# A change to a kernel

A Trainium2 kernel in raw Bass. Each change is traced through the code before it is run; then its result is given, and at the end why.

## The inputs

From the reference program:

~~~python
D_MODEL = 1024
BATCH = 1
SEQ = 2048
DEPTH = 1
A_HEADS = 4
A_DK = 128
A_DV = 128
A_QK = A_HEADS * A_DK
A_WIDTH = A_HEADS * A_DV
CHUNK = 64
B_HEADS = 8
B_KV_HEADS = 2
B_HEAD_DIM = 64
B_GROUP = B_HEADS // B_KV_HEADS
B_WIDTH = B_HEADS * B_HEAD_DIM
B_KV = B_KV_HEADS * B_HEAD_DIM
WINDOW = 128
BLOCK = 128
MIX_WIDTH = A_WIDTH + B_WIDTH
D_FF = -(-8 * D_MODEL // (3 * 256)) * 256
EPS = 1e-6
IN_SIZES = (A_QK, A_QK, A_WIDTH, A_WIDTH, B_WIDTH, B_KV, B_KV)
IN_COLS = sum(IN_SIZES)
SPLITS = tuple(int(s) for s in np.cumsum(IN_SIZES)[:-1])
kernel_name = 'hymba_hgrn2_swa_sink_alibi_block'
_drawn_inputs = setup_inputs
def setup_inputs(seed: int = 0) -> dict:
    key = jax.random.key(seed)
    ks = jax.random.split(key, 13)
    f32 = jnp.float32
    nrm = lambda k, shape, scale: jax.random.normal(k, shape, f32) * scale
    return {
        'x': jax.random.normal(ks[0], (BATCH, SEQ, D_MODEL), f32),
        'ln1_g': 1.0 + nrm(ks[1], (DEPTH, D_MODEL), 0.02),
        'w_in': nrm(ks[2], (DEPTH, D_MODEL, IN_COLS), D_MODEL ** -0.5),
        'lb_logits': nrm(ks[3], (DEPTH + 1, A_QK), 0.1),
        'hgrn_norm_g': 1.0 + nrm(ks[4], (DEPTH, A_WIDTH), 0.02),
        'attn_sinks': nrm(ks[5], (DEPTH, B_HEADS), 0.5),
        'attn_norm_g': 1.0 + nrm(ks[6], (DEPTH, B_WIDTH), 0.02),
        'w_out': nrm(ks[7], (DEPTH, MIX_WIDTH, D_MODEL), MIX_WIDTH ** -0.5),
        'ln2_g': 1.0 + nrm(ks[8], (DEPTH, D_MODEL), 0.02),
        'w_gate': nrm(ks[9], (DEPTH, D_MODEL, D_FF), D_MODEL ** -0.5),
        'w_up': nrm(ks[10], (DEPTH, D_MODEL, D_FF), D_MODEL ** -0.5),
        'w_down': nrm(ks[11], (DEPTH, D_FF, D_MODEL), D_FF ** -0.5),
        'final_g': 1.0 + nrm(ks[12], (D_MODEL,), 0.02),
    }
def setup_inputs(seed=0):
    import zlib
    import numpy as np
    out = dict(_drawn_inputs(seed))
    spreads = {}
    factors = {'lb_logits': 8.0,
     'hgrn_norm_g': 8.0,
     'attn_sinks': 3.336,
     'attn_norm_g': 4.602,
     'ln2_g': 4.975,
     'final_g': 2.888}
    for name, (base, spread) in spreads.items():
        noise = np.random.default_rng([zlib.crc32(name.encode()), seed]).standard_normal(out[name].shape)
        drawn = base * np.exp(spread * noise) if base else spread * noise
        out[name] = __import__('jax').numpy.asarray(drawn.astype(out[name].dtype))
    for name, factor in factors.items():
        out[name] = (out[name] * factor).astype(out[name].dtype)
    return out
~~~

## The kernel

This version passes the check below. Parts that the changes do not touch are left out, as marked.

~~~python
from contextlib import ExitStack
import concourse.bass as bass
from concourse import mybir
F32 = mybir.dt.float32
F32R = mybir.dt.float32r
I32 = mybir.dt.int32
ALU = mybir.AluOpType
ACT = mybir.ActivationFunctionType
AX_X = mybir.AxisListType.X
P = 128
T = 512
TB = T // P
CHUNK = 64
# ... lines 14 to 16 left out
PAIRS = 4
# ... lines 18 to 22 left out
Q_SLOT = (2, 3, 8, 13)
# ... lines 24 to 26 left out
A_UNITS = 4
A_KS = ((0, 1), (4, 5), (6, 7), (2, 3))
# ... lines 29 to 38 stand in the diff
    if slot == 1:
        return 2688
    if slot in Q_SLOT:
        return 2048 + P * Q_SLOT.index(slot)
    a, part = head_part(slot)
    return (512, 0, 1024, 1536)[part] + P * a
def head_part(slot):
    for a, first in enumerate(F_SLOT):
        if 0 <= slot - first < 4:
            return a, slot - first
    return None, None
def head_at(slot, offset):
    return F_SLOT.index(slot - offset) if slot - offset in F_SLOT else None
def step_at(slot, first):
    return slot - first if 0 <= slot - first < STEPS else None
def is_first(n):
    return isinstance(n, int) and n == 0
def block_program(nc, x, ln1_g, w_in, lb_logits, hgrn_norm_g, attn_sinks, attn_norm_g, w_out, ln2_g,
                  w_gate, w_up, w_down, final_g, out):
    S, D = x.shape[1], x.shape[2]
    FF = w_gate.shape[2]
    NSB = S // T
    KD = D // P
    KF = FF // P
    CS = D // P
    assert S % T == 0 and KD == 8 and KF % 2 == 0 and TB == CS // 2
    DOWN_PARTS = [min(8, KF - k) for k in range(0, KF, 8)]
    ND = len(DOWN_PARTS)
# ... lines 67 to 75 left out
    x_t = x.rearrange("o (n p) d -> (o n) p d", p=P)
# ... lines 77 to 83 left out
    with ExitStack() as ctx:
        def sb(name, shape, dt=F32):
            return ctx.enter_context(nc.sbuf_tensor(name, shape, dt))
        def sem(name):
            return ctx.enter_context(nc.semaphore(name))
        def sems(name, n):
            return [sem(f"{name}{i}") for i in range(n)]
# ... lines 91 to 96 left out
        xs = [sb(f"xs{i}", [P, D]) for i in range(2)]
        os_ = [sb(f"os{i}", [P, D]) for i in range(2)]
# ... lines 99 to 101 left out
        g1row = sb("g1row", [P, D])
# ... lines 103 to 107 left out
        ones = sb("ones", [P, CHUNK])
# ... lines 109 to 114 left out
        epst = sb("epst", [P, 1])
        zero = sb("zero", [P, 1])
        xss = sb("xss", [P, 1]); xnrm = sb("xnrm", [P, 1]); xrn = sb("xrn", [P, 1])
        nrm = sb("nrm", [P, TB]); rnrm = sb("rnrm", [P, TB])
# ... lines 119 to 135 left out
        forget, key, cuminv, gateq, ivT, iv, sqo = (
# ... lines 137 to 139 left out
        cum = [tile(f"cum{i}") for i in range(2)]
        qdec = [tile(f"qdec{i}") for i in range(2)]
        gate = [tile(f"gate{i}") for i in range(2)]
        qT = [tile(f"qT{i}") for i in range(PAIRS)]
        pr = [tile(f"pr{i}") for i in range(2)]
        pT = [tile(f"pT{i}") for i in range(2)]
# ... lines 146 to 151 stand in the diff
        factors = os_[1][:, 0:T]
# ... lines 153 to 158 stand in the diff
        s_ini3 = sem("s_ini3")
# ... lines 160 to 165 stand in the diff
        s_lo = sems("s_lo", 2)
        s_group = sem("s_group")
        s_dpart = sem("s_dpart")
        s_xss = sem("s_xss")
        s_xroot = sem("s_xroot")
        s_xr = sem("s_xr")
        s_xn = sem("s_xn")
        s_ptr0 = sem("s_ptr0")
        s_xh = sems("s_xh", 4)
        s_xtr = sem("s_xtr")
        s_xT = sem("s_xT")
        s_nsum = sem("s_nsum")
        s_root = sem("s_root")
        s_rroot = sem("s_rroot")
        s_fac = sem("s_fac")
        s_nmul = sem("s_nmul")
# ... lines 182 to 202 left out
        s_pT = sem("s_pT")
# ... lines 204 to 209 stand in the diff
        s_smul = sem("s_smul")
# ... lines 211 to 219 left out
        s_cum = sem("s_cum")
        s_inv = sem("s_inv")
        s_key0 = sem("s_key0")
        s_key = sem("s_key")
# ... lines 224 to 239 left out
        s_asum = sem("s_asum")
# ... lines 241 to 249 left out
        s_gate = sems("s_gate", 2)
        s_up = sems("s_up", 2)
        s_silu = sems("s_silu", 2)
        s_prod = sems("s_prod", 2)
        s_ahi = sems("s_ahi", 2)
        s_alo = sems("s_alo", 2)
# ... lines 256 to 262 stand in the diff
        INI = 14
        block = ctx.enter_context(nc.Block())
        def wait_group_read(eng, it, slot):
            a, part = head_part(slot)
# ... lines 267 to 270 left out
            elif slot in Q_SLOT:
                eng.wait_ge(s_q, it * PAIRS + Q_SLOT.index(slot) + 1)
# ... lines 273 to 283 left out
        def _(sp):
            sp.dma_start(g1row[:, :], ln1_g[0, :].partition_broadcast(P)).then_inc(s_g1, 16)
            def load(it, s, k, src, nb=8, dst=None):
# ... lines 287 to 296 stand in the diff
                else:
                    sp.wait_ge(s_ptr0, it * 2 * TB + 2 * TB)
                sp.dma_start(xh[b], x_half[bass.ds(it * TB + b, 1), half:half + 1, :, :].rearrange("o h p d -> (o h p) d")
                             ).then_inc(s_xh[b], 16)
# ... lines 301 to 307 stand in the diff
                             allow_slow_non_contiguous=True).then_inc(s_par, 16)
            sp.dma_start(gf[:, :], final_g.rearrange("(k p) -> p k", p=P),
                         allow_slow_non_contiguous=True).then_inc(s_par, 16)
            for l in range(2):
                sp.dma_start(lbl[:, l, :], lb_logits[l, :].rearrange("(k p) -> p k", p=P),
                             allow_slow_non_contiguous=True).then_inc(s_par, 16)
# ... lines 314 to 321 stand in the diff
                    load_in(it, (n,))
                    if n >= IN_GROUPS - TB:
                        load_half(it, 0, n - (IN_GROUPS - TB))
                for n in range(OUT_A, OUT_B):
                    k0 = A_KS[n - OUT_A][0]
                    load(it, n % 2, n // 2, w_out_k[:, k0:k0 + 2, 0:4 * P],
                         dst=raw[n % 2][:, :, :].rearrange("p (k c) n -> p k (c n)", k=2))
# ... lines 329 to 332 left out
                with sp.Fori(0, KF) as j:
                    load(it, 0, j + FFN0 // 2, w_gate_k[:, :, bass.ds(j * P, P)])
                    load(it, 1, j + FFN0 // 2, w_up_k[:, :, bass.ds(j * P, P)])
# ... lines 336 to 342 stand in the diff
                        load(it, m % 2, cc * ND + DOWN0 // 2 + m // 2,
                             w_down_k[:, k0:k0 + nb, bass.ds(cc * 2 * P + half * P, P)], nb)
# ... lines 345 to 348 left out
        def _(pe):
            mm, tr = nc.tensor.matmul, nc.tensor.transpose
# ... lines 351 to 354 left out
            def spread(bank, factors, done):
                for b in range(TB):
                    last = mm(bank[:, b * P:(b + 1) * P], factors[:, b:b + 1].broadcast_to([P, P]), ident[:, :],
                              start=True, stop=True)
# ... lines 359 to 367 stand in the diff
                for half in range(2):
                    if not is_first(it * 2 * TB + 2 * b):
                        pe.wait_ge(s_xulo, it * 2 * TB + 2 * b - 1 + half)
                    for c in range(4):
                        k = 4 * half + c
                        last = tr(X[2 + half][:, c * P:(c + 1) * P], xs[1][:, k * P:(k + 1) * P], ident[:, :])
                    last.then_inc(s_ptr0, 1)
# ... lines 375 to 386 left out
            def out_a(it, n, kks):
                unit = OUT_A + n
                for kk in kks:
# ... lines 390 to 392 left out
                    else:
                        pe.wait_ge(s_yblo, it * PAIRS + k - HEADS + 1)
# ... lines 395 to 397 left out
                if kks[-1] == 1:
# ... lines 399 to 404 stand in the diff
            def scores(it, i):
# ... lines 406 to 408 left out
                if b == 0:
                    pe.wait_ge(s_q, it * PAIRS + p + 1)
# ... lines 411 to 485 left out
                last.then_inc(s_o, 1)
# ... lines 487 to 493 stand in the diff
            def x_turn(it, j):
# ... lines 495 to 500 left out
                for c in range(4):
                    last = tr(X[0][:, c * P:(c + 1) * P], xh[b][:, c * P:(c + 1) * P], ident[:, :])
                last.then_inc(s_xtr, 1)
# ... lines 504 to 520 stand in the diff
                for slot in range(first, end):
                    if slot < IN_GROUPS:
                        group(it, slot)
                    elif slot == OUT_A:
                        for s in (19, 20, 21):
                            wait_group_read(pe, it, s)
                        pe.wait_ge(s_oT, it * PAIRS + PAIRS)
# ... lines 528 to 534 left out
                    if a is not None:
                        head_mul(it, a)
# ... lines 537 to 547 stand in the diff
                    for begin, step in ((SCORE, scores), (P_TURN, p_turn), (PV, pv)):
                        i = step_at(slot, begin)
                        if i is not None:
                            step(it, i)
                    for offset, step in ((V_TURN, iv_turn), (KEYS, keys), (UPDATE, update), (OUTPUT, output),
                                         (NORM_SUM, head_sum)):
                        a = head_at(slot, offset)
                        if a is not None:
                            step(it, a)
# ... lines 557 to 566 stand in the diff
                for c, bank in zip(range(4, CS), (1, 2, 3, 0)):
                    n = OUT_B + c - 4
                    if bank == 1:
                        pe.wait_ge(s_yb, it * PAIRS + PAIRS)
# ... lines 571 to 576 left out
            def ffn_group(it, jj, n):
                pe.wait_ge(s_lo[n % 2], it * UH + FFN0 // 2 + 2 * jj + n // 2 + 1)
                for k in range(KD):
                    if is_first(jj) and n == 0:
                        pe.wait_ge(s_ulo, it * KD + k + 1)
                    last = product(M[n][:, :], n % 2, uhi[:, k, :], ulo[:, k, :], k, k == 0, k == KD - 1)
                last.then_inc(s_group, 1)
            def body(it, final):
                slots(it, SPLIT, SLOTS)
                out_b(it)
                for n in range(4):
# ... lines 588 to 594 stand in the diff
                with pe.Fori(1, KF // 2) as jj:
                    for n in range(4):
# ... lines 597 to 609 stand in the diff
                                               k == 0, k == KF - 1)
                            last.then_inc(s_dpart, 1)
                            if m == PREP_PART and not final:
                                prep(it + 1, cc)
# ... lines 614 to 623 stand in the diff
                    prep(0, b)
# ... lines 625 to 627 left out
        def _(act):
            A = nc.scalar.activation
            act.sem_inc(s_osa, 1)
            for q in s_out:
                act.sem_inc(q, 16)
            act.wait_ge(s_ini, INI)
# ... lines 634 to 644 stand in the diff
                if part == 0:
                    if a:
                        act.wait_ge(s_ktr, it * HEADS + a)
                    A(forget[:, :], bank, ACT.Tanh, scale=0.5).then_inc(s_tf, 1)
                if part == 1:
                    if a:
                        act.wait_ge(s_qdec, it * HEADS + a)
                    A(gateq[:, :], bank, ACT.Tanh, scale=0.5).then_inc(s_tq, 1)
                if part == 2:
                    if a:
                        act.wait_ge(s_ivtr, it * HEADS + a)
                    A(ivT[:, :], bank, ACT.Copy).then_inc(s_iv, 1)
                if part == 3:
                    if a >= 2:
                        act.wait_ge(s_yalo, it * HEADS + a - 1)
                    A(gate[a % 2][:, :], bank, ACT.Tanh, scale=0.5).then_inc(s_tg, 1)
# ... lines 661 to 686 left out
            def scores(it, i):
# ... lines 688 to 691 left out
                for par in range(2):
                    half = pr[w][:, par * 256:(par + 1) * 256]
                    A(half, half, ACT.Exp, scale=0.125, bias=nm[:, w, par:par + 1],
                      accum_out=rs[:, w, par:par + 1])
# ... lines 696 to 701 left out
            def pv(it, i):
                if i % TB == TB - 1:
                    p = i // TB
                    act.wait_ge(s_oT, it * PAIRS + p + 1)
                    A(qT[p][:, :], oT[p][:, :], ACT.Square).then_inc(s_osq, 1)
            def x_turn(it, j):
                half, b = divmod(j, TB)
                act.wait_ge(s_xtr, it * 2 * TB + j + 1)
                A(h[:, 4 * half:4 * half + 4, b * P:(b + 1) * P],
                  X[0][:, :].rearrange("p (c t) -> p c t", c=4), ACT.Copy).then_inc(s_xT, 1)
# ... lines 712 to 722 stand in the diff
                act.dma_start(out_t[bass.ds(it * TB + b, 1), :, :].rearrange("o p d -> (o p) d"),
                              os_[b % 2][:, :]).then_inc(s_out[b % 2], 16)
            def slots(it, first, end, former=None):
                for slot in range(first, end):
# ... lines 727 to 730 left out
                    bank = M[slot % 3][:, :]
                    if slot < IN_GROUPS:
# ... lines 733 to 743 stand in the diff
                        head_group(it, a, part, bank)
                    a = head_at(slot, NORM_MUL)
# ... lines 746 to 750 left out
                    if slot == SWA_SUM:
                        act.wait_ge(s_ssum, it + 1)
                        A(snrm[:, :], X[1][:, 0:TB], ACT.Sqrt, scale=1.0 / (PAIRS * P),
                          bias=epst[:, 0:1]).then_inc(s_sroot, 1)
                    if slot == SWA_MUL:
                        for p in range(PAIRS):
                            act.wait_ge(s_yb, it * PAIRS + p + 1)
                            A(yhi[:, HEADS + p, :], oT[p][:, :], ACT.Copy).then_inc(s_ybhi, 1)
# ... lines 759 to 766 left out
                    if former is not None:
# ... lines 768 to 774 stand in the diff
            def out_b(it):
                wait_unit_used(act, it, OUT_B + 1)
                make_hi(it, (OUT_B + 1) % 2, (OUT_B + 1) // 2)
                for c in range(CS):
# ... lines 779 to 782 left out
                    act.wait_ge(s_h, it * KD + c + 1)
# ... lines 784 to 797 left out
            def body(it, final):
# ... lines 799 to 812 left out
                            silu(it, jj, m // 2)
# ... lines 814 to 819 stand in the diff
                    slots(it + 1, 0, SPLIT, it)
                else:
                    with act.Fori(0, CS // 2 - 1) as cc:
                        down_his(it, cc, range(2, 2 * ND + 2))
# ... lines 824 to 838 stand in the diff
                slots(0, 0, SPLIT)
            over_superblocks(act, prologue, body)
        @block.vector
        def _(dve):
# ... lines 843 to 845 left out
            def parameters():
# ... lines 847 to 856 left out
                V.tensor_tensor(lbs[:, 2, :], lbs[:, 0, :], f_mul[:, :], ALU.mult).then_inc(s_ini2, 1)
                dve.wait_ge(s_ini2, 6)
                V.tensor_scalar(f_mul[:, :], lbs[:, 2, :], -0.5, 0.5, ALU.mult, ALU.add).then_inc(s_ini2, 1)
                V.tensor_scalar(f_add[:, :], lbs[:, 2, :], 0.5, 0.5, ALU.mult, ALU.add).then_inc(s_ini2, 1)
                V.tensor_scalar(ga[:, :], ga[:, :], 0.5, None, ALU.mult).then_inc(s_ini2, 1)
                V.tensor_scalar(nsinks[:, :], sinks[:, :], -1.0, None, ALU.mult).then_inc(s_ini2, 1)
                V.tensor_copy(causal[:, :].bitcast(I32), causal[:, :]).then_inc(s_ini2, 1)
                dve.wait_ge(s_ini2, 11)
            def make_lo(it, s, k, nb=8):
# ... lines 866 to 876 stand in the diff
                for half in range(2):
                    n = it * 2 * TB + 2 * b + half + 1
                    uh, ul = (u[:, 4 * half:4 * half + 4, columns] for u in (uhi, ulo))
                    xT = X[2 + half][:, :].rearrange("p (c t) -> p c t", c=4)
                    dve.wait_ge(s_ptr0, n)
                    V.tensor_scalar(uh, xT, 1.0, None, ALU.mult).then_inc(s_xuhi, 1)
                    dve.wait_ge(s_xuhi, n)
                    V.tensor_tensor(ul, xT, uh.bitcast(F32), ALU.subtract).then_inc(s_xulo, 1)
# ... lines 885 to 916 left out
            def head_group(it, a, part, bank):
                n = it * HEADS + a
                w = a % 2
                if part == 0:
                    dve.wait_ge(s_tf, n + 1)
                    V.tensor_scalar(forget[:, :], forget[:, :], f_mul[:, a:a + 1], f_add[:, a:a + 1],
                                    ALU.mult, ALU.add).then_inc(s_f, 1)
                    dve.wait_ge(s_f, n + 1)
                    if a >= 2:
                        dve.wait_ge(s_kst, n - 1)
                    for c in range(NCH):
# ... lines 928 to 937 stand in the diff
                                           op0=ALU.add, op1=ALU.mult).then_inc(s_qs, 1)
                    dve.wait_ge(s_qs, n + 1)
                    if a >= 2:
# ... lines 941 to 946 stand in the diff
                                           op0=ALU.add, op1=ALU.mult).then_inc(s_gs, 1)
# ... lines 948 to 979 left out
            def head_sum(it, a):
# ... lines 981 to 984 left out
                V.reciprocal(hrnrm[:, :], hnrm[:, :]).then_inc(s_arr, 1)
            def head_mul(it, a):
# ... lines 987 to 989 left out
                V.tensor_tensor(gate[a % 2][:, :], gate[a % 2][:, :], X[3][:, :], ALU.mult).then_inc(s_ya, 1)
            def head_lo(it, a):
                dve.wait_ge(s_yahi, it * HEADS + a + 1)
                V.tensor_tensor(ylo[:, a, :], gate[a % 2][:, :], yhi[:, a, :].bitcast(F32),
# ... lines 994 to 1010 stand in the diff
                    if i is not None:
# ... lines 1012 to 1019 left out
                    bank = M[slot % 3][:, :]
                    if slot == 0:
                        dve.wait_ge(s_group, it * GROUPS + 1)
                        dve.wait_ge(s_kcar, it + 1)
                        for g in range(KV):
# ... lines 1025 to 1033 stand in the diff
                    if slot == SWA_MUL:
                        dve.wait_ge(s_smul, it + 1)
                        for p in range(PAIRS):
                            dve.wait_ge(s_osq, it * PAIRS + p + 1)
                            V.scalar_tensor_tensor(out=oT[p][:, :], in0=oT[p][:, :], scalar=gb[:, p:p + 1],
                                                   in1=X[1][:, :], op0=ALU.mult, op1=ALU.mult).then_inc(s_yb, 1)
                        for p in range(PAIRS):
                            dve.wait_ge(s_ybhi, it * PAIRS + p + 1)
                            V.tensor_tensor(ylo[:, HEADS + p, :], oT[p][:, :], yhi[:, HEADS + p, :].bitcast(F32),
                                            ALU.subtract).then_inc(s_yblo, 1)
# ... lines 1044 to 1049 stand in the diff
                    if i is not None and i % TB == TB - 1:
                        dve.wait_ge(s_pv, it * STEPS + i + 1)
                        V.tensor_copy(oT[i // TB][:, :], M[3][:, :]).then_inc(s_oT, 1)
                    for offset, step in ((KEYS, keys), (UPDATE, update), (OUTPUT, output), (NORM_SUM, head_sum)):
                        a = head_at(slot, offset)
                        if a is not None:
                            step(it, a)
# ... lines 1057 to 1066 stand in the diff
                dve.wait_ge(s_xT, it * 2 * TB + 2 * TB)
                for c in range(CS):
                    if c < 4:
                        bank = M[c]
                    else:
# ... lines 1072 to 1074 left out
                        bank = X[(1, 2, 3, 0)[c - 4]]
# ... lines 1076 to 1091 left out
            def read_up(it, jj, j):
                done = it * (KF // 2) + jj + 1
# ... lines 1094 to 1110 left out
            def add_block(it, cc, half):
                c = cc * 2 + half
                hc = h[:, bass.ds(c, 1), :]
                V.tensor_tensor(hc, hc, M[half][:, :].rearrange("p (o t) -> p o t", o=1),
                                ALU.add).then_inc(s_h2[half], 1)
                dve.wait_ge(s_h2[half], it * (KD // 2) + cc + 2)
# ... lines 1117 to 1122 stand in the diff
                ffn_lo(it, 0, 0)
                ffn_lo(it, 0, 1)
# ... lines 1125 to 1131 stand in the diff
                read_gate(it, 0, 0)
                read_gate(it, 0, 1)
# ... lines 1134 to 1151 left out
                else:
                    with dve.Fori(0, CS // 2 - 1) as cc:
                        down_los(it, cc, range(2, 2 * ND + 2))
                    down_los(it, CS // 2 - 1, range(2, 2 * ND))
# ... lines 1156 to 1171 stand in the diff
            dve.wait_ge(s_ini, INI)
# ... lines 1173 to 1175 left out
        def _(pool):
            G = nc.gpsimd
            for s in s_h2acc:
                pool.sem_inc(s, 1)
            G.memset(ident[:, :], 0.0).then_inc(s_ini, 1)
# ... lines 1181 to 1206 left out
            G.memset(zero[:, :], 0.0).then_inc(s_ini, 1)
# ... lines 1208 to 1210 left out
            def key_steps(it, a):
# ... lines 1212 to 1214 left out
                    pool.wait_ge(s_a, n)
# ... lines 1216 to 1222 stand in the diff
                G.tensor_tensor(kstate[:, :].rearrange("p (c t) -> p c t", c=NCH),
                                key[:, :].rearrange("p (c t) -> p c t", c=NCH),
                                ends.broadcast_to([P, NCH, CHUNK]), ALU.mult).then_inc(s_kst, 1)
            def normalise(it, i):
                pool.wait_ge(s_rd, it * STEPS + i + 1)
                halves = pr[i % 2][:, :].rearrange("p (h k) -> p h k", h=2)
                G.tensor_tensor(halves, halves, rd[:, :].rearrange("p (h o) -> p h o", o=1)
                                .broadcast_to([P, 2, 2 * BLOCK]), ALU.mult).then_inc(s_prob, 1)
# ... lines 1231 to 1233 left out
            def carry_state(it, a):
# ... lines 1235 to 1238 left out
            def slots(it, first, end):
                for slot in range(first, end):
                    if slot == 0:
                        if not is_first(it):
                            pool.wait_ge(s_score, it * STEPS)
                        copy(keys_all[:, :, 0:BLOCK], keys_all[:, :, T:T + BLOCK]).then_inc(s_kcar, 1)
                        if not is_first(it):
                            pool.wait_ge(s_pv, it * STEPS)
                        copy(vals[:, 0, :], vals[:, TB, :]).then_inc(s_vcar, 1)
# ... lines 1248 to 1254 stand in the diff
            acc = sacc[:, 0:T]
            def body(it, final):
                slots(it, SPLIT, SLOTS)
                for c in range(KD):
                    pool.wait_ge(s_hsq, it * KD + c + 1)
# ... lines 1260 to 1294 left out
~~~

## The check

Each version is built for the chip and then run in the instruction-level simulator with its race detector on. The run must end, and the outputs must be finite and agree with the reference within bounds. A version can fail by a data race, a semaphore race, a deadlock, NaN or inf, wrong values, a read of memory that it has not written, or a refusal by the build. The simulator fills memory that was never written with NaN and refuses most reads of bytes that still belong to an earlier tile. The race detector takes semaphore waits and drains, with what follows from them, as order. Queue order serves between TensorE's matmuls and transposes, except in the row-tile case below; on another engine it does not order a compute instruction's write after an earlier compute instruction's read, whatever the distance. It also counts as data races, when nothing orders them, two engines on one PSUM bank and 32-partition quadrant, reads included; two matmuls from different row tiles of one tiling mode into one bank and quadrant; and two Pool instructions in which different Q7 cores both read or both write the same 16 partitions, the cores being counted from each operand's start partition. A wait on an engine's compute instruction covers its earlier compute instructions. Most reads of SBUF or PSUM bytes last written under another tensor's name are refused, padding included.

## Change 1, to the kernel above

~~~diff
--- before.py
+++ after.py
@@ -29,10 +29,11 @@
 XT_SLOT = 19
 SLOTS = 27
 SCORE, P_TURN, PV = 3, 4, 5
+BV_TURN = 2
 SWA_SUM, SWA_MUL = 21, 22
-V_TURN, KEYS, UPDATE, OUTPUT, NORM_SUM, NORM_MUL = 3, 3, 4, 5, 6, 7
+KEY_PRODUCTS, V_TURN, KEYS, UPDATE, OUTPUT, NORM_SUM, NORM_MUL = 2, 3, 3, 4, 5, 6, 7
 PREP_PART = 3
-FINAL_SUM, FINAL_SPREAD, FINAL_SCALE, FINAL_TURN = 0, 1, 1, 3
+FINAL_SUM, FINAL_TURN = 0, 2
 def column_of(slot):
     if slot == 0:
         return 2560
@@ -146,6 +147,7 @@
         oT = [tile(f"oT{i}") for i in range(PAIRS)]
         st = [tile(f"st{i}", (P, 4, P)) for i in range(2)]
         xdump = os_[1]
+        first_x = [xs[0], os_[0]] * 2
         xh = [xs[q // 2][:, (q % 2) * (D // 2):(q % 2 + 1) * (D // 2)] for q in range(4)]
         upn = xs[1][:, 0:T]
         sqs = gu
@@ -153,6 +155,7 @@
         sacc = os_[0]
         M = [ctx.enter_context(nc.psum_tensor(f"M{i}", [P, T], F32)) for i in range(4)]
         X = [ctx.enter_context(nc.psum_tensor(f"X{i}", [P, T], F32)) for i in range(4)]
+        LAST_BANKS = (X[2:4], M[2:4], M[0:2], X[0:2])
         s_par = sem("s_par")
         s_ini = sem("s_ini")
         s_ini2 = sem("s_ini2")
@@ -160,6 +163,7 @@
         s_dst = sem("s_dst")
         s_g1 = sem("s_g1")
         s_raw = sems("s_raw", 2)
+        s_x0 = sems("s_x0_", 2)
         s_x = sem("s_x")
         s_out = sems("s_out", 2)
         s_hi = sems("s_hi", 2)
@@ -204,6 +208,7 @@
         s_pv = sem("s_pv")
         s_oT = sem("s_oT")
         s_osq = sem("s_osq")
+        s_oacc = sem("s_oacc")
         s_ssum = sem("s_ssum")
         s_sroot = sem("s_sroot")
         s_srr = sem("s_srr")
@@ -256,7 +261,7 @@
         s_h2 = sems("s_h2", 2)
         s_h2sq = sems("s_h2sq", 2)
         s_h2acc = sems("s_h2acc", 2)
-        s_fin = sem("s_fin")
+        s_fin = sems("s_fin", 2)
         s_ftr = sem("s_ftr")
         s_osa = sem("s_osa")
         s_osb = sem("s_osb")
@@ -287,10 +292,10 @@
                 if not is_first(it * UH + k):
                     sp.wait_ge(s_lo[s], it * UH + k)
                 sp.dma_start(raw[s][:, 0:nb, :] if dst is None else dst, src).then_inc(s_raw[s], 16)
-            def load_x(it, b):
-                sp.wait_ge(s_xn, it * TB + b + 1)
-                sp.dma_start(xs[0][:, :], x_t[bass.ds(it * TB + b, 1), :, :].rearrange("o p d -> (o p) d")
-                             ).then_inc(s_x, 16)
+            def load_x(it, b, dst, done, buffers):
+                sp.wait_ge(s_xn, it * TB + b + 2 - buffers)
+                sp.dma_start(dst[:, :], x_t[bass.ds(it * TB + b, 1), :, :].rearrange("o p d -> (o p) d")
+                             ).then_inc(done, 16)
             def load_half(it, half, b):
                 if half:
                     sp.wait_ge(s_xtr, it * 2 * TB + b + 1)
@@ -301,7 +306,8 @@
             def load_in(it, units):
                 for n in units:
                     load(it, n % 2, n // 2, w_in_k[:, :, column_of(n):column_of(n) + P])
-            load_x(0, 0)
+            for b in range(2):
+                load_x(0, b, first_x[b], s_x0[b], 2)
             load_in(0, (0,))
             for dst, src in ((g2, ln2_g), (ga, hgrn_norm_g), (gb, attn_norm_g)):
                 sp.dma_start(dst[:, :], src.rearrange("o (k p) -> p (o k)", p=P),
@@ -314,8 +320,8 @@
             sp.dma_start(sinks[:, :], attn_sinks[0, :].partition_broadcast(P)).then_inc(s_par, 16)
             def prologue():
                 load_in(0, (1,))
-                for b in range(1, TB):
-                    load_x(0, b)
+                for b in range(2, TB):
+                    load_x(0, b, first_x[b], s_x0[b % 2], 2)
                 load_in(0, range(2, SPLIT + 2))
             def body(it, final):
                 for n in range(SPLIT + 2, IN_GROUPS):
@@ -336,7 +342,7 @@
                 with sp.Fori(0, CS // 2) as cc:
                     if not final:
                         sp.wait_ge(s_xtr, it * 2 * TB + 2 * TB)
-                        load_x(it + 1, cc)
+                        load_x(it + 1, cc, xs[0], s_x, 1)
                     for m in range(2 * ND):
                         half, part = divmod(m, ND)
                         k0, nb = 8 * part, DOWN_PARTS[part]
@@ -359,9 +365,7 @@
                 last.then_inc(done, 1)
             def sums(bank, squares, done):
                 for b in range(TB):
-                    for n, sq in enumerate(squares):
-                        last = mm(bank[:, b:b + 1], sq[:, b * P:(b + 1) * P], ones[:, 0:1],
-                                  start=(n == 0), stop=(n == len(squares) - 1))
+                    last = mm(bank[:, b:b + 1], squares[:, b * P:(b + 1) * P], ones[:, 0:1], start=True, stop=True)
                 last.then_inc(done, 1)
             def prep(it, b):
                 pe.wait_ge(s_xn, it * TB + b + 2)
@@ -399,6 +403,8 @@
                     last.then_inc(s_group, 1)
             def v_values(it):
                 pe.wait_ge(s_bvT, it + 1)
+                if not is_first(it):
+                    pe.wait_ge(s_rroot, it * 2)
                 for b in range(TB):
                     last = tr(X[1][:, b * P:(b + 1) * P], ivT[:, b * P:(b + 1) * P], ident[:, :])
                 last.then_inc(s_vtr, 1)
@@ -487,7 +493,7 @@
             def head_sum(it, a):
                 pe.wait_ge(s_sq, it * HEADS + a + 1)
                 pe.wait_ge(s_st, it * NCH * HEADS + NCH * a + NCH)
-                sums(X[3], [sqo], s_asum)
+                sums(X[3], sqo, s_asum)
             def head_mul(it, a):
                 pe.wait_ge(s_arr, it * HEADS + a + 1)
                 spread(X[3], hrnrm, s_amul)
@@ -504,17 +510,13 @@
             def final_sum(it):
                 for half in range(2):
                     pe.wait_ge(s_h2acc[half], it * (KD // 2) + KD // 2 + 1)
-                sums(X[2], [sacc], s_nsum)
-            def final_spread(it):
-                pe.wait_ge(s_rroot, it * 2 + 2)
-                spread(X[3], rnrm, s_nmul)
-            def final_turn(it, b):
-                pe.wait_ge(s_fin, it * KD + KD)
-                for half in range(2):
-                    if b:
-                        pe.wait_ge((s_osa, s_osb)[half], it * TB + b + 1)
+                sums(X[1], sacc, s_nsum)
+            def final_turn(it, b, banks):
+                for s in s_fin:
+                    pe.wait_ge(s, it * (KD // 2) + KD // 2)
+                for half, bank in enumerate(banks):
                     for c in range(4):
-                        last = tr(X[2 + half][:, c * P:(c + 1) * P], h[:, 4 * half + c, b * P:(b + 1) * P],
+                        last = tr(bank[:, c * P:(c + 1) * P], h[:, 4 * half + c, b * P:(b + 1) * P],
                                   ident[:, :])
                     last.then_inc(s_ftr, 1)
             def slots(it, first, end, former=None):
@@ -537,11 +539,11 @@
                     a = head_at(slot, UPDATE)
                     if a is not None:
                         key_turn(it, a)
-                    if slot == 1:
+                    if slot == BV_TURN:
                         v_values(it)
                     if slot == SWA_SUM:
-                        pe.wait_ge(s_osq, it * PAIRS + PAIRS)
-                        sums(X[1], qT, s_ssum)
+                        pe.wait_ge(s_oacc, it * (PAIRS - 1) + PAIRS - 1)
+                        sums(X[1], qT[0], s_ssum)
                     if slot == SWA_MUL:
                         pe.wait_ge(s_srr, it + 1)
                         spread(X[1], srnrm, s_smul)
@@ -557,10 +559,12 @@
                     if former is not None:
                         if slot == FINAL_SUM:
                             final_sum(former)
-                        if slot == FINAL_SPREAD:
-                            final_spread(former)
-                        if 0 <= slot - FINAL_TURN < TB:
-                            final_turn(former, slot - FINAL_TURN)
+                        b = slot - FINAL_TURN
+                        if 0 <= b < TB:
+                            if b:
+                                pe.wait_ge(s_osa, former * TB + b + 1)
+                                pe.wait_ge(s_osb, former * TB + b + 1)
+                            final_turn(former, b, X[2:4])
                     if 0 <= slot - XT_SLOT < 2 * TB:
                         x_turn(it, slot - XT_SLOT)
             def out_b(it):
@@ -588,7 +592,7 @@
                     ffn_group(it, 0, n)
                     if n == 1:
                         pe.wait_ge(s_hacc, it * KD + KD)
-                        sums(X[0], [sacc], s_nsum)
+                        sums(X[0], sacc, s_nsum)
                     if n == 2:
                         pe.wait_ge(s_rroot, it * 2 + 1)
                         spread(X[1], rnrm, s_nmul)
@@ -597,13 +601,14 @@
                         pe.wait_ge((s_gate, s_up)[n % 2][n // 2], it * (KF // 2) + jj)
                         ffn_group(it, jj, n)
                 with pe.Fori(0, CS // 2) as cc:
-                    for j in range(2):
-                        pe.wait_ge(s_alo[j], (it + 1) * (KF // 2))
                     for half in range(2):
                         pe.wait_ge(s_h2[half], it * (KD // 2) + cc + 1)
                         for part in range(ND):
                             m = half * ND + part
                             pe.wait_ge(s_lo[m % 2], it * UH + DOWN0 // 2 + cc * ND + m // 2 + 1)
+                            if part in (0, ND - 1):
+                                for j in range(2):
+                                    pe.wait_ge(s_alo[j], it * (KF // 2) + KF // 2 - (part == 0))
                             for kb in range(DOWN_PARTS[part]):
                                 k = 8 * part + kb
                                 last = product(M[half][:, :], m % 2, ahi[:, k, :], alo[:, k, :], kb,
@@ -614,10 +619,12 @@
                 if not final:
                     slots(it + 1, 0, SPLIT, it)
                 else:
+                    final_turn(it, 0, LAST_BANKS[0])
                     final_sum(it)
-                    final_spread(it)
-                    for b in range(TB):
-                        final_turn(it, b)
+                    for b in range(1, TB):
+                        if b == TB - 1:
+                            pe.wait_ge(s_rroot, it * 2 + 2)
+                        final_turn(it, b, LAST_BANKS[b])
             def prologue():
                 pe.wait_ge(s_ini, INI)
                 for b in range(TB):
@@ -634,11 +641,14 @@
             def make_hi(it, s, k, nb=8):
                 act.wait_ge(s_raw[s], it * (UH * 16) + k * 16 + 16)
                 A(whi[s][:, 0:nb, :], raw[s][:, 0:nb, :], ACT.Copy).then_inc(s_hi[s], 1)
-            def prep(it, b):
-                act.wait_ge(s_x, it * TB * 16 + b * 16 + 16)
+            def prep(it, b, src=xs[0]):
+                if is_first(it):
+                    act.wait_ge(s_x0[b % 2], 16 * (b // 2 + 1))
+                else:
+                    act.wait_ge(s_x, (it - 1) * (TB * 16) + b * 16 + 16)
                 if not is_first(it * TB + b):
                     act.wait_ge(s_xr, it * TB + b)
-                A(xdump[:, :], xs[0][:, :], ACT.Square, accum_out=xss[:, :]).then_inc(s_xss, 1)
+                A(xdump[:, :], src[:, :], ACT.Square, accum_out=xss[:, :]).then_inc(s_xss, 1)
                 act.wait_ge(s_xss, it * TB + b + 1)
                 A(xnrm[:, :], xss[:, :], ACT.Sqrt, scale=1.0 / D, bias=epst[:, 0:1]).then_inc(s_xroot, 1)
             def head_group(it, a, part, bank):
@@ -712,11 +722,12 @@
             def final_sum(it):
                 act.wait_ge(s_nsum, it * 2 + 2)
                 act.wait_ge(s_rroot, it * 2 + 1)
-                A(nrm[:, :], X[2][:, 0:TB], ACT.Sqrt, scale=1.0 / D, bias=epst[:, 0:1]).then_inc(s_root, 1)
-            def final_turn(it, b):
+                A(nrm[:, :], X[1][:, 0:TB], ACT.Sqrt, scale=1.0 / D, bias=epst[:, 0:1]).then_inc(s_root, 1)
+            def final_turn(it, b, banks):
+                act.wait_ge(s_rroot, it * 2 + 2)
                 act.wait_ge(s_ftr, it * 2 * TB + 2 * b + 1)
                 act.wait_ge(s_out[b % 2], it * 32 + 16 * (b // 2) + 16)
-                A(os_[b % 2][:, 0:D // 2], X[2][:, :], ACT.Copy).then_inc(s_osa, 1)
+                A(os_[b % 2][:, 0:D // 2], banks[0][:, :], ACT.Copy, scale=rnrm[:, b:b + 1]).then_inc(s_osa, 1)
             def store(it, b):
                 act.wait_ge(s_osa, it * TB + b + 2)
                 act.wait_ge(s_osb, it * TB + b + 2)
@@ -733,11 +744,12 @@
                         act.wait_ge(s_group, it * GROUPS + slot + 1)
                     if slot == 1:
                         A(ivT[:, :], bank, ACT.Copy).then_inc(s_bvT, 1)
+                    if slot == BV_TURN:
                         act.wait_ge(s_vtr, it + 1)
                         act.wait_ge(s_vcar, it + 1)
                         A(vals[:, 1:TB + 1, :], X[1][:, :].rearrange("p (b k) -> p b k", b=TB),
                           ACT.Copy).then_inc(s_vals, 1)
-                    elif slot in Q_SLOT:
+                    if slot in Q_SLOT:
                         A(qT[Q_SLOT.index(slot)][:, :], bank, ACT.Copy).then_inc(s_q, 1)
                     a, part = head_part(slot)
                     if a is not None:
@@ -768,7 +780,7 @@
                         if slot == FINAL_SUM:
                             final_sum(former)
                         if 0 <= slot - FINAL_TURN < TB:
-                            final_turn(former, slot - FINAL_TURN)
+                            final_turn(former, slot - FINAL_TURN, X[2:4])
                             store(former, slot - FINAL_TURN)
                     if 0 <= slot - XT_SLOT < 2 * TB:
                         x_turn(it, slot - XT_SLOT)
@@ -814,6 +826,7 @@
                 if not final:
                     with act.Fori(0, CS // 2) as cc:
                         down_his(it, cc, range(2, 4))
+                        act.wait_ge(s_alo[1], (it + 1) * (KF // 2))
                         act.wait_ge(s_out[1], it * 32 + 16)
                         prep(it + 1, cc)
                         down_his(it, cc, range(4, 2 * ND + 2))
@@ -824,15 +837,15 @@
                     down_his(it, CS // 2 - 1, range(2, 2 * ND))
                     final_sum(it)
                     for b in range(TB):
-                        final_turn(it, b)
+                        final_turn(it, b, LAST_BANKS[b])
                         store(it, b)
                     for q in s_out:
                         act.wait_ge(q, NSB * 32 + 16)
             def prologue():
-                prep(0, 0)
-                make_hi(0, 0, 0)
-                for b in range(1, TB):
-                    prep(0, b)
+                for b in range(TB):
+                    prep(0, b, first_x[b])
+                    if b == 0:
+                        make_hi(0, 0, 0)
                 make_hi(0, 1, 0)
                 act.wait_ge(s_ini2, 3)
                 A(lbs[:, 0:2, :], lbs[:, 2:4, :], ACT.Exp).then_inc(s_ini3, 1)
@@ -866,11 +879,11 @@
                 dve.wait_ge(s_hi[s], it * UH + k + 1)
                 V.tensor_tensor(wlo[s][:, 0:nb, :], raw[s][:, 0:nb, :], whi[s][:, 0:nb, :].bitcast(F32),
                                 ALU.subtract).then_inc(s_lo[s], 1)
-            def prep(it, b):
+            def prep(it, b, src=xs[0]):
                 dve.wait_ge(s_xroot, it * TB + b + 1)
                 V.reciprocal(xrn[:, :], xnrm[:, :]).then_inc(s_xr, 1)
                 dve.wait_ge(s_xr, it * TB + b + 1)
-                V.scalar_tensor_tensor(out=xs[1][:, :], in0=xs[0][:, :], scalar=xrn[:, 0:1], in1=g1row[:, :],
+                V.scalar_tensor_tensor(out=xs[1][:, :], in0=src[:, :], scalar=xrn[:, 0:1], in1=g1row[:, :],
                                        op0=ALU.mult, op1=ALU.mult).then_inc(s_xn, 1)
             def prep_split(it, b):
                 columns = bass.ds(b * P, P)
@@ -928,10 +941,6 @@
                         r = slice(c * CHUNK, (c + 1) * CHUNK)
                         last = V.tensor_tensor_scan(cum[w][:, r], forget[:, r], ones[:, :], 1.0, ALU.mult, ALU.mult)
                     last.then_inc(s_cum, 1)
-                    dve.wait_ge(s_cum, n + 1)
-                    if a:
-                        dve.wait_ge(s_key, n)
-                    V.reciprocal(cuminv[:, :], cum[w][:, :]).then_inc(s_inv, 1)
                 if part == 1:
                     dve.wait_ge(s_tq, n + 1)
                     V.scalar_tensor_tensor(out=gateq[:, :], in0=gateq[:, :], scalar=1.0, in1=bank,
@@ -941,6 +950,12 @@
                         dve.wait_ge(s_o, n - 1)
                     V.scalar_tensor_tensor(out=qdec[w][:, :], in0=gateq[:, :], scalar=0.5, in1=cum[w][:, :],
                                            op0=ALU.mult, op1=ALU.mult).then_inc(s_qdec, 1)
+                if part in (1, 2):
+                    half = slice((part - 1) * (T // 2), part * (T // 2))
+                    dve.wait_ge(s_cum, n + 1)
+                    if a:
+                        dve.wait_ge(s_key, n)
+                    V.reciprocal(cuminv[:, half], cum[w][:, half]).then_inc(s_inv, 1)
                 if part == 3:
                     dve.wait_ge(s_tg, n + 1)
                     V.scalar_tensor_tensor(out=gate[w][:, :], in0=gate[w][:, :], scalar=1.0, in1=bank,
@@ -994,17 +1009,14 @@
                                 ALU.subtract).then_inc(s_yalo, 1)
             def final_sum(it):
                 dve.wait_ge(s_root, it * 2 + 2)
-                dve.wait_ge(s_nmul, it * 2 + 1)
+                dve.wait_ge(s_nmul, it + 1)
                 V.reciprocal(rnrm[:, :], nrm[:, :]).then_inc(s_rroot, 1)
-            def final_scale(it):
-                dve.wait_ge(s_nmul, it * 2 + 2)
-                for k in range(KD):
-                    V.scalar_tensor_tensor(out=h[:, k, :], in0=h[:, k, :], scalar=gf[:, k:k + 1],
-                                           in1=X[3][:, :], op0=ALU.mult, op1=ALU.mult).then_inc(s_fin, 1)
-            def final_turn(it, b):
+            def final_turn(it, b, banks):
+                dve.wait_ge(s_rroot, it * 2 + 2)
                 dve.wait_ge(s_ftr, it * 2 * TB + 2 * b + 2)
                 dve.wait_ge(s_out[b % 2], it * 32 + 16 * (b // 2) + 16)
-                V.tensor_copy(os_[b % 2][:, D // 2:D], X[3][:, :]).then_inc(s_osb, 1)
+                V.tensor_scalar(os_[b % 2][:, D // 2:D], banks[1][:, :], rnrm[:, b:b + 1], None,
+                                ALU.mult).then_inc(s_osb, 1)
             def slots(it, first, end, former=None):
                 for slot in range(first, end):
                     i = step_at(slot, P_TURN)
@@ -1025,9 +1037,6 @@
                             for par in range(2):
                                 V.tensor_copy(keyz[64 * par:64 * par + 64, g, par, BLOCK:BLOCK + T],
                                               M[0][64 * g:64 * g + 64, :]).then_inc(s_k, 1)
-                    a, part = head_part(slot)
-                    if a is not None:
-                        head_group(it, a, part, bank)
                     if slot == SWA_SUM:
                         dve.wait_ge(s_sroot, it + 1)
                         V.reciprocal(srnrm[:, :], snrm[:, :]).then_inc(s_srr, 1)
@@ -1044,6 +1053,9 @@
                     i = step_at(slot, SCORE)
                     if i is not None:
                         scores(it, i)
+                    a, part = head_part(slot)
+                    if a is not None:
+                        head_group(it, a, part, bank)
                     if mul is not None:
                         head_lo(it, mul)
                     i = step_at(slot, PV)
@@ -1057,10 +1069,8 @@
                     if former is not None:
                         if slot == FINAL_SUM:
                             final_sum(former)
-                        if slot == FINAL_SCALE:
-                            final_scale(former)
                         if 0 <= slot - FINAL_TURN < TB:
-                            final_turn(former, slot - FINAL_TURN)
+                            final_turn(former, slot - FINAL_TURN, X[2:4])
             def out_b(it):
                 wait_unit_used(dve, it, OUT_B + 1)
                 make_lo(it, (OUT_B + 1) % 2, (OUT_B + 1) // 2)
@@ -1117,6 +1127,8 @@
                 dve.wait_ge(s_h2acc[half], it * (KD // 2) + cc + 1)
                 V.tensor_tensor(sqs[half][:, :].rearrange("p (o t) -> p o t", o=1), hc, hc,
                                 ALU.mult).then_inc(s_h2sq[half], 1)
+                dve.wait_ge(s_h2sq[half], it * (KD // 2) + cc + 1)
+                V.tensor_scalar(hc, hc, gf[:, bass.ds(c, 1)], None, ALU.mult).then_inc(s_fin[half], 1)
             def body(it, final):
                 slots(it, SPLIT, SLOTS)
                 out_b(it)
@@ -1125,7 +1137,7 @@
                 dve.wait_ge(s_root, it * 2 + 1)
                 V.reciprocal(rnrm[:, :], nrm[:, :]).then_inc(s_rroot, 1)
                 ffn_lo(it, 0, 2)
-                dve.wait_ge(s_nmul, it * 2 + 1)
+                dve.wait_ge(s_nmul, it + 1)
                 dve.wait_ge(s_out[1], it * 32 + 16)
                 V.tensor_copy(factors, X[1][:, :]).then_inc(s_fac, 1)
                 dve.wait_ge(s_fac, it + 1)
@@ -1156,16 +1168,14 @@
                     dve.wait_ge(s_dpart, (it + 1) * DPARTS)
                     add_block(it, CS // 2 - 1, 1)
                     final_sum(it)
-                    final_scale(it)
                     for b in range(TB):
-                        final_turn(it, b)
+                        final_turn(it, b, LAST_BANKS[b])
             def prologue():
-                prep(0, 0)
-                prep_split(0, 0)
-                make_lo(0, 0, 0)
-                for b in range(1, TB):
-                    prep(0, b)
+                for b in range(TB):
+                    prep(0, b, first_x[b])
                     prep_split(0, b)
+                    if b == 0:
+                        make_lo(0, 0, 0)
                 make_lo(0, 1, 0)
                 parameters()
                 slots(0, 0, SPLIT)
@@ -1216,7 +1226,7 @@
                 G.tensor_tensor(key[:, :], ones[:, 0:1].broadcast_to([P, T]), forget[:, :],
                                 ALU.subtract).then_inc(s_key0, 1)
                 pool.wait_ge(s_key0, n + 1)
-                pool.wait_ge(s_inv, n + 1)
+                pool.wait_ge(s_inv, 2 * n + 2)
                 G.tensor_tensor(key[:, :], key[:, :], cuminv[:, :], ALU.mult).then_inc(s_key, 1)
                 pool.wait_ge(s_key, n + 1)
                 ends = cum[a % 2][:, :].rearrange("p (c t) -> p c t", c=NCH)[:, :, CHUNK - 1:CHUNK]
@@ -1248,7 +1258,14 @@
                     i = step_at(slot, P_TURN)
                     if i is not None:
                         normalise(it, i)
-                    for offset, step in ((0, key_steps), (OUTPUT, carry_state)):
+                    i = step_at(slot, PV)
+                    if i is not None and i % TB == TB - 1 and i >= TB:
+                        p = i // TB
+                        pool.wait_ge(s_osq, it * PAIRS + p + 1)
+                        if p >= 2:
+                            pool.wait_ge(s_oacc, it * (PAIRS - 1) + p - 1)
+                        G.tensor_tensor(qT[0][:, :], qT[0][:, :], qT[p][:, :], ALU.add).then_inc(s_oacc, 1)
+                    for offset, step in ((KEY_PRODUCTS, key_steps), (OUTPUT, carry_state)):
                         a = head_at(slot, offset)
                         if a is not None:
                             step(it, a)
~~~

### Trace

1. Inventory.
- Constants: `BV_TURN = 2`, `KEY_PRODUCTS = 2`. `FINAL_SPREAD` and `FINAL_SCALE` go, and `FINAL_TURN` moves from 3 to 2.
- Buffers and banks: `first_x` alternates xs[0] and os_[0]. `LAST_BANKS` names four bank pairs.
- Semaphores: s_x0 (2) and s_oacc are new, and s_fin becomes two.
- sp: `load_x` takes a destination, a semaphore and a buffer count. Two x loads are issued first.
- PE: `sums` takes one square tile. `v_values` moves to slot 2 with an s_rroot wait. The final sum goes to X[1], the final spread goes, and the s_alo waits are split by part.
- Act: prep takes a source. The X[1] copy moves to slot 2. The final copy is scaled by rnrm. There is a new s_alo[1] wait.
- DVE: cuminv is built in halves at parts 1 and 2, `head_group` runs after `scores`, h is scaled by gf in `add_block`, and the final turn is scaled by rnrm.
- Pool: it waits s_inv 2n+2, runs `key_steps` at F+2, and accumulates squares into qT[0].

2. Slot numbers. There are 22 input groups. Slots 0 and 1 are K and V, and Q takes 2, 3, 8 and 13. The heads then fill 4-7, 9-12, 14-17 and 18-21, so F = 4, 9, 14, 18 (the F_SLOT line is left out; this follows from the columns). KF = 22, DOWN_PARTS = [8,8,6], ND = 3.

3. First x loads. The wait is s_xn >= b+2-2 = b. The PE count `b + 2` implies an initial increment of 1. Load 2 into xs[0] waits for 2, which is the normalisation of block 0. Load 3 into os_[0] waits for 3, block 1. That DVE instruction waited s_xroot, so the Act read is covered too. s_x0[0] reaches 16 then 32, and load 2 is issued only after load 0 was consumed, so no two in-flight loads share a semaphore. Act waits 16*(b//2+1). The Act dump goes to os_[1], not os_[0]. Pool first uses os_[0] as sacc behind s_hsq, much later.

4. Later loads. s_x no longer counts superblock 0. For prep(it+1) Act waits it*64 + b*16 + 16, while the loads made in body `it` bring s_x from it*64 upward. The counts agree.

5. X[1] in slots 0 to 2. PE writes the sum at slot 0, Act reads it into nrm, and DVE's reciprocal raises s_rroot to 2*former+2 = 2*it. `pe.wait_ge(s_rroot, it * 2)` before `v_values` is exactly that value. Does a later writer of X[1] overtake Act's vals copy, now at slot 2? Scores wait s_q, and Act issues the q copy after the vals copy in slot 2, so s_q still covers it. The bank lines of `scores` are left out. Act waits s_vtr before the q copy, and PE emits `v_values` in slot 2 without needing s_q, so there is no cycle.

6. cuminv halves. For head 0, n=0: slot 5 writes columns 0-255 and slot 6 writes 256-511, so s_inv is 2. Pool at slot 6 waits 2. For head 3, n=3: slots 19 and 20 give 8, and Pool waits 8. Overwrite: both halves wait s_key n, the previous head's product. Act reuses forget for the next head only after s_ktr, which follows the key product. The cum buffer is reused after s_kst n-1, and that Pool instruction followed both reciprocals.

7. Deadlock among the moved parts. DVE slot 21: SWA_SUM now precedes head 3 part 3. It waits s_sroot, from Act slot 21, which waits s_ssum from PE slot 21. PE needs s_oacc from Pool slot 20 and s_arr of head 2 from DVE slot 20. None needs DVE's part 3, so no cycle forms. PE's wait for group 21's read comes at slot 22. In other slots DVE scores depend on PE scores of the same slot, while the group bank needed there was freed by slot-3.

8. Pool accumulation. At slots 12, 16 and 20, p = 1, 2, 3. The waits are s_osq p+1, then s_oacc it*3+1 and it*3+2, and PE waits it*3+3. Act's square at slot 20 needs s_oT from DVE slot 20. Beyond its own scans, DVE's part 2 there waits only head 2's key, made at Pool slot 16. So Pool's wait ahead of head 3's `key_steps` resolves. The next Act write of qT[0] follows s_ssum. The operands are SBUF, legal for Pool, on the same partitions.

9. Down projection. Part 0 waits s_alo >= it*11+10, so k up to 19 is ready, and parts 0 and 1 read k 0-15. Part 2 waits for the full 11 before k 16-21. Could M[0] be overwritten while the last gate is unread? The s_alo wait of 10 no longer proves that read. There is still the wait on s_lo for down unit 0, a DVE instruction that covers earlier DVE ones. Whether `read_gate` of jj=10, j=0 precedes it stands in left-out lines 1134-1151. Unit 0 refills slot 0 after group n=2 of jj=10, which comes later than group n=0. The order is plausible but not visible. M[1] is first written after the full wait.

10. Act's dump into os_[1], the factors buffer, previously leaned on PE's full wait. The new `act.wait_ge(s_alo[1], (it + 1) * (KF // 2))` closes it. Its producer needs Act's last silu, which should precede the down loop (partly left out).

11. Final scaling. DVE squares hc, waits s_h2sq, then multiplies by gf column c. Squares therefore use unscaled h. PE waits 4 per half on each s_fin. Transposed rows are tokens, so rnrm[:, b] is the right per-partition scale on both Act and DVE, each of which waits s_rroot it*2+2. ScalarE and VectorE read PSUM legally.

12. rnrm and nrm reuse. The next rnrm write waits s_root from Act, which followed its own rnrm reads and the s_osb wait in `store`. So both readers are covered. s_nmul now has one increment per superblock, and both waits use it+1. os_[0] is written only after s_rroot, hence after PE read sacc.

13. Last superblock. Turn 0 uses X[2],X[3]; 1 uses M[2],M[3]; 2 uses M[0],M[1], whose `add_block` reads precede s_fin; 3 uses X[0],X[1] after s_rroot, past Act's read of the sum. Each block has its own pair, so no extra waits are needed. In the slot form, osa and osb >= former*4+b+1 includes the initial increment.

14. h is overwritten by `x_turn` from slot 19. Act reached `store` of block 3 through s_osb, which DVE raised after the second s_ftr. That covers all h reads.

15. Weighing. Nothing printed gives a fault. The riskiest new access is the first down matmul into M[0], which rests on the s_lo wait and on a left-out DVE order. A data race there would be the first failure if the order were otherwise. The forecast is a pass.

Verdict before the run: it passes the check (chance of passing: 75 in 100).

### Result

The version passed the check.

## Why change 1 passed

A near version failed with a semaphore race:

~~~text
SemaphoreRace: Activation (I-4322) waits for semaphore $108 s_x >= 16, which can be met by SP (I-84) (incremented it to 16) and also by SP (I-86) (incremented it to 32): on hardware the wait may pass after either.
~~~

From that version to this one:

~~~diff
--- before.py
+++ after.py
@@ -164,4 +164,5 @@
         s_g1 = sem("s_g1")
         s_raw = sems("s_raw", 2)
+        s_x0 = sems("s_x0_", 2)
         s_x = sem("s_x")
         s_out = sems("s_out", 2)
@@ -292,8 +293,8 @@
                     sp.wait_ge(s_lo[s], it * UH + k)
                 sp.dma_start(raw[s][:, 0:nb, :] if dst is None else dst, src).then_inc(s_raw[s], 16)
-            def load_x(it, b, dst=xs[0], buffers=1):
+            def load_x(it, b, dst, done, buffers):
                 sp.wait_ge(s_xn, it * TB + b + 2 - buffers)
                 sp.dma_start(dst[:, :], x_t[bass.ds(it * TB + b, 1), :, :].rearrange("o p d -> (o p) d")
-                             ).then_inc(s_x, 16)
+                             ).then_inc(done, 16)
             def load_half(it, half, b):
                 if half:
@@ -306,6 +307,6 @@
                 for n in units:
                     load(it, n % 2, n // 2, w_in_k[:, :, column_of(n):column_of(n) + P])
-            load_x(0, 0, first_x[0], 2)
-            load_x(0, 1, first_x[1], 2)
+            for b in range(2):
+                load_x(0, b, first_x[b], s_x0[b], 2)
             load_in(0, (0,))
             for dst, src in ((g2, ln2_g), (ga, hgrn_norm_g), (gb, attn_norm_g)):
@@ -321,5 +322,5 @@
                 load_in(0, (1,))
                 for b in range(2, TB):
-                    load_x(0, b, first_x[b], 2)
+                    load_x(0, b, first_x[b], s_x0[b % 2], 2)
                 load_in(0, range(2, SPLIT + 2))
             def body(it, final):
@@ -342,5 +343,5 @@
                     if not final:
                         sp.wait_ge(s_xtr, it * 2 * TB + 2 * TB)
-                        load_x(it + 1, cc)
+                        load_x(it + 1, cc, xs[0], s_x, 1)
                     for m in range(2 * ND):
                         half, part = divmod(m, ND)
@@ -642,5 +643,8 @@
                 A(whi[s][:, 0:nb, :], raw[s][:, 0:nb, :], ACT.Copy).then_inc(s_hi[s], 1)
             def prep(it, b, src=xs[0]):
-                act.wait_ge(s_x, it * TB * 16 + b * 16 + 16)
+                if is_first(it):
+                    act.wait_ge(s_x0[b % 2], 16 * (b // 2 + 1))
+                else:
+                    act.wait_ge(s_x, (it - 1) * (TB * 16) + b * 16 + 16)
                 if not is_first(it * TB + b):
                     act.wait_ge(s_xr, it * TB + b)
@@ -823,4 +827,5 @@
                     with act.Fori(0, CS // 2) as cc:
                         down_his(it, cc, range(2, 4))
+                        act.wait_ge(s_alo[1], (it + 1) * (KF // 2))
                         act.wait_ge(s_out[1], it * 32 + 16)
                         prep(it + 1, cc)
~~~

The easiest break is the doubled first x load. The waits `it * TB + b + 2 - buffers` with two buffers are 0 and 1 for loads 0 and 1. The initial increment of `s_xn`, implied by PE's `b + 2`, already meets both, so two DMAs are in flight together. The near version raised one `s_x` from both, and Act's first wait was `s_x >= 16`. The message names exactly that: SP I-84 brings it to 16, I-86 to 32, and either may satisfy I-4322. Act could then square `xs[0]` before block 0 has landed.

The rule is in the message and in the Trainium skill's DMA page, which asks for one semaphore per in-flight slot, because engine completions of a later DMA can fill the count.

Here `s_x0[b % 2]` gives each buffer its own semaphore. Load 2 waits `s_xn >= 2` and load 3 waits for 3, that is after blocks 0 and 1 were normalised, so each semaphore has one load in flight. Act waits 16, 16, 32, 32. Later superblocks use one buffer: each load waits for the preceding normalisation, and `(it - 1) * (TB * 16) + b * 16 + 16` counts `s_x` from zero after the first superblock.

The trace in hindsight. The forecast was right. Step 3 decided it: no two in-flight loads share a semaphore; step 4 closed the rebased `s_x` count. Recounted: 22 groups, F = 4, 9, 14, 18; `s_inv` 2 for head 0 and 8 for head 3; accumulation at slots 12, 16 and 20; `s_alo` 10 makes k up to 19 ready.

Step 9 rested on the left-out order of `read_gate` before the down lows, step 5 on the left-out bank of `scores`, and step 10 partly on left-out lines. The pass settles all three for the simulator, not for a chip. The step 15 ranking put the M[0] write as the riskiest access; the near run shows that the first loads were a real one as well.

To carry over. When a change lets a second DMA be issued before the wait that counts only the first has passed, check that the second has its own semaphore or that its increment is ordered after the first's, and that the later waits on the old semaphore are recounted for the loads moved off it.
